# A change to a kernel

A Trainium2 kernel in raw Bass. Each change is traced through the code before it is run; then its result is given, and at the end why.

## The inputs

From the reference program:

~~~python
D_MODEL = 2048
BATCH = 1
SEQ = 256
DEPTH = 1
CHUNK = 64
NORM_EPS = 1e-6
RWKV_HEAD_DIM = 64
RWKV_HEADS = D_MODEL // RWKV_HEAD_DIM
RWKV_DECAY_LORA = 96
RWKV_AAA_LORA = 96
RWKV_GATE_LORA = 256
RWKV_GN_EPS = 64e-5
GDN_HEAD_DIM = 128
GDN_HEADS = D_MODEL // GDN_HEAD_DIM
GDN_CONV = 4
D_FF = -(-8 * D_MODEL // (3 * 256)) * 256
RWKV_SPLITS = (D_MODEL, D_MODEL, D_MODEL, RWKV_DECAY_LORA, RWKV_AAA_LORA, RWKV_GATE_LORA)
RWKV_COLS = sum(RWKV_SPLITS)
IN_SPLITS = (RWKV_COLS, 3 * D_MODEL, D_MODEL, GDN_HEADS, GDN_HEADS, D_MODEL, D_MODEL)
IN_COLS = sum(IN_SPLITS)
kernel_name = 'hybrid_rwkv7_gdn_sandwich_block'
_drawn_inputs = setup_inputs
def setup_inputs(seed: int = 0) -> dict:
    key = jax.random.key(seed)
    ks = jax.random.split(key, 26)
    L, D = DEPTH, D_MODEL
    nrm = lambda kk, shape, s: s * jax.random.normal(kk, shape, jnp.float32)
    gain = lambda kk, shape: 1.0 + nrm(kk, shape, 0.05)
    dt = jnp.exp(jax.random.uniform(ks[21], (L, GDN_HEADS), jnp.float32, math.log(1e-3), math.log(1e-1)))
    return {
        'x': nrm(ks[0], (BATCH, SEQ, D), 1.0),
        'norm_mix_pre': gain(ks[1], (L, D)),
        'norm_mix_post': gain(ks[2], (L, D)),
        'norm_ffn_pre': gain(ks[3], (L, D)),
        'norm_ffn_post': gain(ks[4], (L, D)),
        'w_in': nrm(ks[5], (L, D, IN_COLS), D ** -0.5),
        'rwkv_mix': jax.random.uniform(ks[6], (L, RWKV_COLS), jnp.float32),
        'rwkv_w0': jnp.linspace(-5.0, 1.0, D, dtype=jnp.float32)[None, :] + nrm(ks[7], (L, D), 0.1),
        'rwkv_w2': nrm(ks[8], (L, RWKV_DECAY_LORA, D), 0.1 * RWKV_DECAY_LORA ** -0.5),
        'rwkv_a0': nrm(ks[9], (L, D), 0.1),
        'rwkv_a2': nrm(ks[10], (L, RWKV_AAA_LORA, D), 0.1 * RWKV_AAA_LORA ** -0.5),
        'rwkv_g2': nrm(ks[11], (L, RWKV_GATE_LORA, D), RWKV_GATE_LORA ** -0.5),
        'rwkv_k_k': 0.85 + nrm(ks[12], (L, D), 0.05),
        'rwkv_k_a': gain(ks[13], (L, D)),
        'rwkv_r_k': nrm(ks[14], (L, RWKV_HEADS, RWKV_HEAD_DIM), 0.1),
        'rwkv_ln_w': gain(ks[15], (L, D)),
        'rwkv_ln_b': nrm(ks[16], (L, D), 0.02),
        'gdn_conv_w': nrm(ks[17], (L, GDN_CONV, 3 * D), GDN_CONV ** -0.5),
        'gdn_a_log': jnp.log(jax.random.uniform(ks[18], (L, GDN_HEADS), jnp.float32, 1.0, 16.0)),
        'gdn_dt_bias': dt + jnp.log(-jnp.expm1(-dt)),
        'gdn_norm_w': gain(ks[19], (L, GDN_HEAD_DIM)),
        'w_out': nrm(ks[20], (L, D, D), D ** -0.5),
        'ffn_w_gate': nrm(ks[22], (L, D, D_FF), D ** -0.5),
        'ffn_w_up': nrm(ks[23], (L, D, D_FF), D ** -0.5),
        'ffn_w_down': nrm(ks[24], (L, D_FF, D), D_FF ** -0.5),
    }
def setup_inputs(seed=0):
    import zlib
    import numpy as np
    out = dict(_drawn_inputs(seed))
    spreads = {}
    factors = {'rwkv_w2': 8.0, 'rwkv_k_k': 4.411, 'rwkv_ln_b': 5.102}
    for name, (base, spread) in spreads.items():
        noise = np.random.default_rng([zlib.crc32(name.encode()), seed]).standard_normal(out[name].shape)
        drawn = base * np.exp(spread * noise) if base else spread * noise
        out[name] = jnp.asarray(drawn.astype(out[name].dtype))
    for name, factor in factors.items():
        out[name] = (out[name] * factor).astype(out[name].dtype)
    return out
~~~

## The kernel

This version passes the check below. Parts that the changes do not touch are left out, as marked.

~~~python
from contextlib import ExitStack
import math
import numpy as np
import concourse.bass as bass
from concourse import mybir
F32 = mybir.dt.float32
F32R = mybir.dt.float32r
I32 = mybir.dt.int32
ALU = mybir.AluOpType
ACT = mybir.ActivationFunctionType
AX = mybir.AxisListType
P = 128
D = 2048
T = 256
NT = T // P
KC = D // P
NU = D // P
CH = 64
RH = 64
BK = 32
# ... lines 21 to 23 left out
LORA_W, LORA_A, LORA_G = 96, 96, 256
# ... lines 25 to 29 left out
NORM_EPS = 1e-6
GN_EPS = 64e-5
KAPPA = math.exp(-0.5)
PW = 384
QU = 24
QL = 16
LW = 480
OW = (344, 344, 344, 344, 336, 336)
OAT = (0, 344, 688, 1032, 1376, 1712)
OP = len(OW)
# ... lines 40 to 42 left out
QBUF = 4
LEAD = 2
FIRST = 18
(MIX_R, MIX_K, MIX_V, W0, A0, K_K, K_A, R_K) = range(8)
TAP = (8, 11, 16, 19)
NORM1, NORM2 = 14, 15
OMM, OKA, HW0, HA0 = 22, 25, 26, 27
NPAR = 28
class Steps:
    def __init__(self, sem, names):
        self.sem, self.names, self.n, self.next = sem, list(names), len(names), 0
        assert len(set(names)) == len(names)
    def at(self, name):
        assert self.names[self.next] == name, (name, self.names[self.next])
        self.next = (self.next + 1) % self.n
        return 1
    def after(self, name, unit=0, lag=0):
        return unit * self.n + (self.names.index(name) + 1 - lag * self.n)
    def step(self, name, ins):
        ins.then_inc(self.sem, self.at(name))
def rsqrt_names(tag):
    return [f"{tag}{i}" for i in range(11)]
def rsqrt(nc, dve, done, tag, unit, y, v, t, lag=0):
    names = iter(rsqrt_names(tag))
    def step(ins):
        name = next(names)
        done.step(name, ins)
        dve.wait_ge(done.sem, done.after(name, unit, lag))
    step(nc.vector.tensor_scalar(y.bitcast(I32), v.bitcast(I32), -0.5, 1597463007.0, ALU.mult, ALU.add))
    step(nc.vector.tensor_scalar(v, v, -0.5, None, ALU.mult))
    for _ in range(3):
        step(nc.vector.tensor_tensor(t, y, y, ALU.mult))
        step(nc.vector.tensor_tensor(t, t, v, ALU.mult))
        step(nc.vector.scalar_tensor_tensor(y, t, 1.5, y, ALU.add, ALU.mult))
def root_names(tag, columns):
    return [f"{tag}{k}{c}" for k in ("y", "v", "t0", "z0", "t1", "z1", "t2", "z2") for c in range(columns)]
def root(nc, dve, done, tag, y, v, w):
    columns = y.shape[1]
    def after(name):
        dve.wait_ge(done.sem, done.after(name))
    def at(x, c):
        return x[:, c:c + 1]
    for c in range(columns):
        done.step(f"{tag}y{c}", nc.vector.tensor_scalar(at(y, c).bitcast(I32), at(v, c).bitcast(I32), -0.5, 1597463007.0,
                                                        ALU.mult, ALU.add))
    for c in range(columns):
        done.step(f"{tag}v{c}", nc.vector.tensor_scalar(at(w, c), at(v, c), -0.5, None, ALU.mult))
    for i in range(3):
        for c in range(columns):
            after(f"{tag}z{i - 1}{c}" if i else f"{tag}v{c}")
            done.step(f"{tag}t{i}{c}", nc.vector.scalar_tensor_tensor(at(v, c), at(y, c), at(w, c), at(y, c),
                                                                      ALU.mult, ALU.mult))
        for c in range(columns):
            after(f"{tag}t{i}{c}")
            done.step(f"{tag}z{i}{c}", nc.vector.scalar_tensor_tensor(at(y, c), at(v, c), 1.5, at(y, c), ALU.add, ALU.mult))
    for c in range(columns):
        after(f"{tag}z2{c}")
def build(nc, a, out):
    with ExitStack() as ctx:
        def sb(name, shape, dt=F32, c=ctx):
            return c.enter_context(nc.sbuf_tensor(name, shape, dt))
        def sem(name):
            return ctx.enter_context(nc.semaphore(name))
        ps = ctx.enter_context(nc.psum_tensor("ps", [P, 8, 512], F32))
        xh = sb("xh", [P, KC, T], F32R)
        xl = sb("xl", [P, KC, T], F32R)
        ident = sb("ident", [P, P])
        par = sb("par", [P, NPAR, NU])
        par2 = par[:].rearrange("p a b -> p (a b)")
        keep = sb("keep", [P, KC, T])
        mixT = keep
        stage = sb("stage", [P, 3 * 8 * PW])
        hi_all = sb("hi_all", [P, QBUF * 2 * PW], F32R)
        lo_all = sb("lo_all", [P, QBUF * 2 * PW], F32R)
        early = sb("early", [P, 3 * D])
        x1 = early[:, 0:2 * D].rearrange("p (t n) -> p t n", t=NT)
        row = early[:, 2 * D:3 * D]
        ssy = sb("ssy", [P, NT, OP])
        late = sb("late", [P, 17 * T])
        scaled = late[:, 0:2 * D].rearrange("p (t n) -> p t n", t=NT)
        part = keep[:].rearrange("p a b -> p (a b)").rearrange("p (t n) -> p t n", t=NT)
        weights_in = [sem(f"weights_in{i}") for i in range(3)]
# ... lines 125 to 131 stand in the diff
        front_sem = [sem(f"{e}_front") for e in ("pe", "act", "dve", "pool")]
        back_sem = [sem(f"{e}_back") for e in ("pe", "act", "dve", "pool")]
        lora_in, gate_in, lnw_in, lnb_in = sem("lora_in"), sem("gate_in"), sem("lnw_in"), sem("lnb_in")
        w_in3 = a["w_in"][0].rearrange("(kc p) n -> p kc n", p=P)
        mix_ctx = ctx.enter_context(ExitStack())
        def mb(name, shape, dt=F32):
            return sb(name, shape, dt, mix_ctx)
        raw = [stage[:, 8 * PW * i:8 * PW * (i + 1)].rearrange("p (k n) -> p k n", k=8) for i in range(3)]
        pu = mb("pu", [P, NT, 3 * PW])
        hi, lo = ([x[:, 2 * PW * i:2 * PW * (i + 1)].rearrange("p (k n) -> p k n", k=2) for i in range(QBUF)]
                  for x in (hi_all, lo_all))
        tlw = mb("tlw", [LORA_W, T])
        tla = mb("tla", [LORA_A, T])
        tlg = mb("tlg", [P, 2, T])
        bg = mb("bg", [P, NT, 2, NU])
        up_masks = mb("up_masks", [P, 2, P])
        strict_up = up_masks[:, 0, :]
        cum_up = up_masks[:, 1, :]
        strict_lo = mb("strict_lo", [P, P])
        fold2 = mb("fold2", [P, 2, CH])
        lev = mb("lev", [P, 5, BK])
        eye = mb("eye", [P, BK])
        ones = mb("ones", [P, 1])
        halves = mb("halves", [P, 1])
        headsel = mb("headsel", [P, 2])
        eps4 = mb("eps4", [P, 4])
        st_scale = mb("st_scale", [P, 6])
# ... lines 159 to 164 stand in the diff
            if j == 1:
                return [COL_QKV + u * P, COL_QKV + D + u * P, COL_QKV + 2 * D + u * P]
            return [COL_Z + u * P, COL_GATE + u * P, COL_GATE + D + u * P]
        def load_unit_weights(sp, u):
            for i in range(6):
                j, half = i // 2, i % 2
                fill = 4 + i
                sp.wait_ge(lo_ready, 24 * u + (4 * fill - 8))
                for seg, col in enumerate(columns(j, u)):
                    sp.dma_start(raw[fill % 3][:, :, seg * P:(seg + 1) * P],
# ... lines 175 to 186 left out
        def split_hi(act, u, q):
            fill = q // 4 + (0 if u is None else 4)
            arrived = 48 * (fill // 3 + 1)
            act.wait_ge(weights_in[fill % 3], arrived if u is None else 96 * u + arrived)
            if not (u is None and q < QBUF):
                act.wait_ge(quantum_done, count(u, q + 1 - QBUF))
            nc.scalar.activation(split_of(hi, u, q), raw_quantum(u, q), ACT.Copy).then_inc(hi_ready, 1)
        def split_lo(dve, u, q):
            dve.wait_ge(hi_ready, count(u, q + 1))
            nc.vector.tensor_tensor(split_of(lo, u, q), raw_quantum(u, q),
                                    split_of(hi, u, q).bitcast(F32), ALU.subtract).then_inc(lo_ready, 1)
        def product(o, kc, t, high, low):
            xs = slice(t * P, (t + 1) * P)
# ... lines 200 to 202 left out
        def project(pe, u, q):
            j = q // 8
            if q % 8 == 0 and not (isinstance(u, int) and u + j == 0):
                pe.wait_ge(pass_out, 3 * u + (2 + j))
            pe.wait_ge(lo_ready, count(u, q + 1))
            for k in range(2):
                for t in range(NT):
                    last = product(ps[:, 6 + t, 0:PW], 2 * (q % 8) + k, t, hi[q % QBUF][:, k, :], lo[q % QBUF][:, k, :])
            last.then_inc(quantum_done, 1)
        def project_lora(pe, q):
            pe.wait_ge(lo_ready, count(None, q + 1))
            for t in range(NT):
                last = product(ps[:, 4 + t, 0:LW], q, t, split_of(hi, None, q), split_of(lo, None, q))
            last.then_inc(quantum_done, 1)
# ... lines 217 to 223 stand in the diff
        mixed_hi, mixed_lo = sem("mixed_hi"), sem("mixed_lo")
        out_sum, out_square, out_scaled = sem("out_sum"), sem("out_square"), sem("out_scaled")
        x1_in, row_in = sem("x1_in"), sem("row_in")
        w_out3 = a["w_out"][0].rearrange("(kc p) n -> p kc n", p=P)
        junk_out = mb("junk_out", [P, OW[0]])
        def out_pass(n):
            return n // OG if n < OQ else n - OQ
        def out_columns(n):
            p = out_pass(n)
            return slice(OAT[p], OAT[p] + OW[p])
# ... lines 234 to 252 left out
        def load_out_weights(sp):
            for j in range(2 * OP + 2):
                sp.wait_ge(lo_ready, QALL + out_last(j - 3) + 1 if j >= 3 else 24 * (NU - 1) + (4 * (10 + j) - 8))
                to = out_raw(j)
                if j < 2 * OP:
                    k0, cs = 8 * (j % 2), slice(OAT[j // 2], OAT[j // 2] + OW[j // 2])
                    for k1, k2 in ((0, 3), (3, 6), (6, 8)) if j % 2 == 0 else ((0, 2), (2, 4), (4, 6)):
                        sp.dma_start(to[:, k1:k2, :], w_out3[:, k0 + k1:k0 + k2, cs]).then_inc(weights_in[(4 + j) % 3], 16)
                else:
                    c0 = (0, OAT[4])[j - 2 * OP]
# ... lines 263 to 265 left out
        def out_hi(act, n):
            j = out_fill(n)
            act.wait_ge(weights_in[(4 + j) % 3], 96 * NU + 48 * ((4 + j) // 3 + 1))
            act.wait_ge(quantum_done, QALL + (n + 1 - QBUF))
            nc.scalar.activation(hi[n % QBUF][:, :, 0:OW[out_pass(n)]], out_quantum(n), ACT.Copy).then_inc(hi_ready, 1)
# ... lines 271 to 281 left out
        def out_pe(pe, n, bank, kc0, first):
            pe.wait_ge(lo_ready, QALL + n + 1)
            w = OW[out_pass(n)]
            for k in range(2):
                kc = kc0 + k
                for t in range(NT):
                    xs, o = slice(t * P, (t + 1) * P), ps[:, bank + t, 0:w]
# ... lines 289 to 293 left out
        def out_part_pe(pe, n):
            p, g = out_pass(n), n % OG
            if g == 0:
                pe.wait_ge(pass_out, 3 * NU + 2 + (p if p < 3 else p - 1))
            pe.wait_ge(mixed_lo, g + 1)
            out_pe(pe, n, part_bank(p), 2 * g, g == 0)
        def out_last_pe(pe, p):
            if p == 0:
                pe.wait_ge(mixed_lo, OG + 2)
            pe.wait_ge(pass_out, 3 * NU + 2 + min(p + 5, OP))
# ... lines 304 to 306 left out
        def take_part(act, p):
            act.wait_ge(quantum_done, QALL + OG * (p + 1))
            b = part_bank(p)
            nc.scalar.activation(part[:, :, OAT[p]:OAT[p] + OW[p]], ps[:, b:b + NT, 0:OW[p]], ACT.Copy).then_inc(pass_out, 1)
        def mix_hi(act, g):
            act.wait_ge(quantum_done, count(NU - 1, 17 + g))
            nc.scalar.activation(xh[:, 2 * g:2 * g + 2, :], mixT[:, 2 * g:2 * g + 2, :], ACT.Copy).then_inc(mixed_hi, 1)
# ... lines 314 to 317 left out
        def out_sum_dve(dve, p):
            dve.wait_ge(quantum_done, QALL + OQ + p + 1)
            dve.wait_ge(pass_out, 3 * NU + 2 + p + 1)
            cs, b = slice(OAT[p], OAT[p] + OW[p]), last_bank(p)
            nc.vector.tensor_tensor(part[:, :, cs], part[:, :, cs], ps[:, b:b + NT, 0:OW[p]], ALU.add).then_inc(out_sum, 1)
        def out_scale_dve(dve, p):
# ... lines 324 to 326 left out
            cs = slice(OAT[p], OAT[p] + OW[p])
            nc.vector.tensor_tensor(scaled[:, :, cs], part[:, :, cs], row[:, cs].unsqueeze(1).to_broadcast([P, NT, OW[p]]),
                                    ALU.mult).then_inc(out_scaled, 1)
        def out_square_act(act, p):
            act.wait_ge(out_sum, p + 1)
            for t in range(NT):
                if p + t:
                    act.wait_ge(out_square, NT * p + t)
# ... lines 335 to 347 stand in the diff
                    pe.wait_ge(read_out.sem, read_out.after(f"lo{g - 4}"))
                for k in range(2):
                    for t in range(NT):
                        last = nc.tensor.transpose(ps[:, bank + g % 4, k * T + t * P:k * T + (t + 1) * P],
                                                   src[:, t, (2 * g + k) * P:(2 * g + k + 1) * P], ident[:])
                done.step(f"x{g}", last)
        def transpose_x_act(act, done, turned, weight, groups=G8, bank=0):
            for g in groups:
                act.wait_ge(turned.sem, turned.after(f"x{g}"))
                for k in range(2):
                    kc = 2 * g + k
                    last = nc.scalar.activation(xh[:, kc, :], ps[:, bank + g % 4, k * T:(k + 1) * T], ACT.Copy,
                                                scale=par[:, weight, kc:kc + 1])
                done.step(f"hi{g}", last)
        def transpose_x_dve(dve, done, high, weight, groups=G8, bank=0):
            for g in groups:
                dve.wait_ge(high.sem, high.after(f"hi{g}"))
                for k in range(2):
                    kc = 2 * g + k
                    last = nc.vector.scalar_tensor_tensor(
                        xl[:, kc, :], ps[:, bank + g % 4, k * T:(k + 1) * T], par[:, weight, kc:kc + 1],
                        xh[:, kc, :].bitcast(F32), ALU.mult, ALU.subtract)
                done.step(f"lo{g}", last)
        CB = 512
# ... lines 372 to 386 left out
        def stage_hi(act, n, b, src, ahead=1):
            if not (isinstance(n, int) and n <= ahead):
                act.wait_ge(ffn_used, n - ahead)
            nc.scalar.activation(whi[b], src, ACT.Copy).then_inc(ffn_hi, 1)
        def stage_lo(dve, n, b, src):
            dve.wait_ge(ffn_hi, n + 1)
            nc.vector.tensor_tensor(wlo[b], src, whi[b].bitcast(F32), ALU.subtract).then_inc(ffn_lo, 1)
        def stage_mm(pe, n, b, left_hi, left_lo, o, first, tokens=range(NT)):
            pe.wait_ge(ffn_lo, n + 1)
            for k in range(2):
                for t in tokens:
                    xs = slice(t * P, (t + 1) * P)
# ... lines 399 to 410 left out
        def load_lora(eng, u):
            eng.dma_start(w2s[:], a["rwkv_w2"][0][:, bass.ds(u * P, P)]).then_inc(lora_in, 16)
            eng.dma_start(a2s[:], a["rwkv_a2"][0][:, bass.ds(u * P, P)]).then_inc(lora_in, 16)
        def load_gate(eng, u):
            g2 = a["rwkv_g2"][0].rearrange("(k p) n -> p k n", p=P)
            eng.dma_start(g2s[:], g2[:, :, bass.ds(u * P, P)]).then_inc(gate_in, 16)
        def load_lnw(eng, u):
            eng.dma_start(lnw[:], a["rwkv_ln_w"][0][bass.ds(u * P, P)].partition_broadcast(P)).then_inc(lnw_in, 16)
        def load_lnb(eng, u):
            eng.dma_start(lnb[:], a["rwkv_ln_b"][0][bass.ds(u * P, P)].partition_broadcast(P)).then_inc(lnb_in, 16)
        N_SMALL = 7
        N_ROWS = 14
        with ExitStack() as c1:
            def tb(name, shape, dt=F32):
                return sb(name, shape, dt, c1)
            xt = tb("xt", [P, NT, D])
# ... lines 427 to 433 stand in the diff
            lomm = tb("lomm", [P, 4])
            lf = tb("lf", [P, 4, T])
            alog = tb("alog", [P, NU])
            dtb = tb("dtb", [P, NU])
            sp1 = tb("sp1", [P, NT, NU])
            sp2 = tb("sp2", [P, NT, NU])
            wide = tb("wide", [P, P])
            lora_cols = ((0, LORA_W), (LORA_W, LORA_A), (LORA_W + LORA_A, P), (LORA_W + LORA_A + P, P))
            def rows(v):
                return v.rearrange("(u p) -> u p", p=P)
            mix = a["rwkv_mix"][0]
# ... lines 445 to 460 stand in the diff
                    made = [0]
                    def chain(ins):
                        made[0] += 1
                        ins.then_inc(masks_made, 1)
                        pool.wait_ge(masks_made, made[0])
                    def keep(tile, pattern, base, cm, op=ALU.is_ge, fill=0.0):
                        chain(nc.gpsimd.affine_select(out=tile, in_=tile, compare_op=op, fill=fill, base=base,
# ... lines 468 to 473 stand in the diff
                        chain(nc.gpsimd.memset(tile, 1.0))
                        keep(chunks(tile), [[CH, 2], [1, CH]], base, -1)
                        keep(chunks(tile), [[-CH, 2], [0, CH]], 0, 1)
                    chain(nc.gpsimd.memset(strict_lo[:], 1.0))
                    keep(chunks(strict_lo[:]), [[-CH, 2], [-1, CH]], -1, 1)
                    keep(chunks(strict_lo[:]), [[CH, 2], [0, CH]], CH - 1, -1)
                    chain(nc.gpsimd.tensor_tensor(fold2[:], up_masks[:, :, 0:CH], up_masks[:, :, CH:P], ALU.add))
                    def fold(dst, tile):
                        chain(nc.gpsimd.tensor_tensor(dst, tile[:, 0:BK], tile[:, BK:2 * BK], ALU.add))
                        for q in (2, 3):
                            chain(nc.gpsimd.tensor_tensor(dst, dst, tile[:, BK * q:BK * q + BK], ALU.add))
                    for i in range(5):
                        m = 1 << i
                        nb = P // (2 * m)
                        v = wide[:].rearrange("p (b e j) -> p b e j", e=2, j=m)
                        chain(nc.gpsimd.memset(wide[:], 0.0))
                        chain(nc.gpsimd.memset(v[:, :, 0, :], 1.0))
                        keep(v[:, :, 0, :], [[-2 * m, nb], [0, m]], -m, 1)
# ... lines 492 to 498 stand in the diff
                    keep(headsel[:, 1:2], [[0, 1]], -RH, 1)
                    chain(nc.gpsimd.memset(restart[:], 1.0))
                    chain(nc.gpsimd.memset(restart[:].rearrange("p (c j) -> p c j", j=CH)[:, :, 0:1], 0.0))
                    nc.gpsimd.memset(eps4[:, 0:2], 1e-6)
                    nc.gpsimd.memset(eps4[:, 2:4], 4e-6)
                    nc.gpsimd.memset(st_scale[:, 0:4], 1.0 / RH)
                    nc.gpsimd.memset(st_scale[:, 4:6], 1.0 / P)
                    nc.gpsimd.memset(st_eps[:, 0:4], GN_EPS)
                    nc.gpsimd.memset(st_eps[:, 4:6], NORM_EPS)
# ... lines 508 to 552 stand in the diff
                    act.wait_ge(D_.sem, D_.after("lomm3"))
                    for i, (_, n) in enumerate(lora_cols):
                        A.step(f"un{i}", nc.scalar.activation(
                            lf[0:n, i, :], ps[0:n, i // 2, (i % 2) * T:(i % 2 + 1) * T], ACT.Copy,
                            scale=lomm[0:n, i:i + 1]))
                    split_hi(act, 0, 6)
                    act.wait_ge(D_.sem, D_.after("shift3"))
                    A.step("tlw", nc.scalar.activation(tlw[:], lf[0:LORA_W, 0, :], ACT.Tanh))
                    A.step("tla", nc.scalar.activation(tla[:], lf[0:LORA_A, 1, :], ACT.Copy))
                    A.step("tlg", nc.scalar.activation(tlg[:], lf[:, 2:4, :], ACT.Tanh, scale=0.5))
                    act.wait_ge(pass_out, 2)
                    A.step("beta", nc.scalar.activation(bg[:, :, 0, :], lp[:, :, 448:464], ACT.Tanh, scale=0.5))
                    A.step("alog", nc.scalar.activation(alog[:], alog[:], ACT.Exp))
# ... lines 566 to 568 left out
                    act.wait_ge(D_.sem, D_.after("yabs"))
# ... lines 570 to 572 left out
                    for q in range(10, FIRST + LEAD):
                        split_hi(act, 0, q)
                        if q == 17:
                            take_out(act, 0, 1)
                @block.vector
                def _(dve):
                    A, D_, Pe = pre_act, pre_dve, pre_pe
# ... lines 580 to 612 stand in the diff
                    for i, (_, n) in enumerate(lora_cols):
                        src = ps[0:n, i // 2, (i % 2) * T:(i % 2 + 1) * T]
                        step(f"shift{i}", nc.vector.scalar_tensor_tensor(
                            lf[0:n, i, 1:T], src[:, 0:T - 1], lmix[0:n, i:i + 1], lf[0:n, i, 1:T],
                            ALU.mult, ALU.add))
                    split_lo(dve, 0, 6)
# ... lines 619 to 621 left out
                    step("y", nc.vector.tensor_tensor(sp2[:], lp[:, :, 464:480],
                                                      dtb[:].unsqueeze(1).to_broadcast([P, NT, NU]), ALU.add))
                    step("ymax", nc.vector.tensor_scalar(sp1[:], sp2[:], 0.0, -2.0, ALU.max, ALU.mult))
                    step("yabs", nc.vector.tensor_tensor(sp1[:], sp1[:], sp2[:], ALU.add))
                    for q in range(7, 11):
                        split_lo(dve, 0, q)
                    dve.wait_ge(A.sem, A.after("ln"))
                    step("sp", nc.vector.scalar_tensor_tensor(sp2[:], sp2[:], 0.0, sp1[:], ALU.max, ALU.add))
                    step("g", nc.vector.scalar_tensor_tensor(
                        bg[:, :, 1, :], sp2[:], -1.0, alog[:].unsqueeze(1).to_broadcast([P, NT, NU]),
                        ALU.mult, ALU.mult))
                    for q in range(11, FIRST + LEAD):
                        split_lo(dve, 0, q)
# ... lines 635 to 650 stand in the diff
                    for i, (c0, n) in enumerate(lora_cols):
                        for t in range(NT):
                            last = nc.tensor.transpose(
                                ps[0:n, i // 2, (i % 2) * T + t * P:(i % 2) * T + (t + 1) * P],
                                lp[:, t, c0:c0 + n], ident[:])
                    Pe.step("lora", last)
                    for q in range(4, FIRST):
                        project(pe, 0, q)
        with ExitStack() as c2:
            def tb(name, shape, dt=F32):
                return sb(name, shape, dt, c2)
# ... lines 662 to 695 left out
            xs = tb("xs", [P, 6, BK])
# ... lines 697 to 711 left out
            rs = tb("rs", [P, 6])
# ... lines 713 to 740 left out
            E, A, V, G = (Steps(m, names) for m, names in zip(front_sem, (pe_names, act_names, dve_names, pool_names)))
# ... lines 742 to 756 left out
                def after(steps, name):
                    wait(pe, steps, name, u, lag)
# ... lines 759 to 807 left out
            def turn_pe(pe, u, lag):
                wait(pe, VB, "mix", u, lag)
# ... lines 810 to 812 left out
            def mix_pe(pe, u, prev, more):
# ... lines 814 to 825 left out
                def after(steps, name):
                    wait(pe, steps, name, u)
                pe.wait_ge(pass_out, pass_columns(u, 1))
# ... lines 829 to 1015 left out
            def mix_act(act, u, prev, more):
# ... lines 1017 to 1032 left out
                def after(steps, name):
                    wait(act, steps, name, u)
# ... lines 1035 to 1132 left out
                for b, even in enumerate(QUADS[0::2]):
                    fn(f"xf{b}", xt_[even, :, QUADS[1]], ps[even, 2, T:T + 6 * BK].rearrange("p (a j) -> p a j", a=6),
                       scale=-1.0)
# ... lines 1136 to 1173 left out
                def after(steps, name):
                    wait(dve, steps, name, u, lag)
# ... lines 1176 to 1197 left out
                def after(steps, name):
                    wait(dve, steps, name, u, lag)
# ... lines 1200 to 1240 left out
            def mix_dve(dve, u, prev, more):
# ... lines 1242 to 1258 left out
                def after(steps, name):
                    wait(dve, steps, name, u)
# ... lines 1261 to 1270 left out
                def conv(j, i, x, bank, at):
# ... lines 1272 to 1407 left out
                if prev:
                    wait(dve, VB, "mix", u, 1)
# ... lines 1410 to 1447 left out
                def after(steps, name):
                    wait(pool, steps, name, u)
# ... lines 1450 to 1482 left out
            with nc.Block() as block:
                @block.sync
                def _(sp):
# ... lines 1486 to 1488 left out
                    wait(sp, V, "xi", NU - 1)
                    wait(sp, E, "g", NU - 1)
                    wait(sp, A, "kd1", NU - 1)
                    sp.dma_start(x1, a["x"][0].rearrange("(t p) n -> p t n", p=P)).then_inc(x1_in, 16)
                    sp.dma_start(row, a["norm_mix_post"][0].partition_broadcast(P)).then_inc(row_in, 16)
                    for f, split in enumerate((OQ, OQ + 4, OQ + 4, OQ + OP)):
                        sp.wait_ge(lo_ready, QALL + split)
                        load_ffn(sp, 0, f)
                @block.gpsimd
                def _(pool):
# ... lines 1499 to 1505 left out
                def _(act):
# ... lines 1507 to 1512 left out
                def _(dve):
# ... lines 1514 to 1519 left out
                def _(pe):
# ... lines 1521 to 1547 left out
        A = Steps(sem("ffn_act"), [f"hi{g}" for g in G8] + ["ss0", "ss1"])
        V = Steps(sem("ffn_dve"), ["sum", "var"] + root_names("p", NT) + ["x0", "x1"]
# ... lines 1550 to 1553 left out
        E = Steps(sem("ffn_pe"), [f"x{g}" for g in G8])
# ... lines 1555 to 1563 left out
        with nc.Block() as block:
            @block.sync
            def _(sp):
                for f in range(4, 8):
                    sp.wait_ge(ffn_lo, 2 * f - 6)
                    load_ffn(sp, 0, f)
                sp.dma_start(row, a["norm_ffn_post"][0].partition_broadcast(P)).then_inc(row2_in, 16)
                with sp.Fori(1, FB) as jb:
                    for f in range(8):
                        sp.wait_ge(ffn_lo, jb * QF + 2 * f - 6)
                        load_ffn(sp, jb, f)
                def load_down(j, s, split):
                    sp.wait_ge(ffn_lo, split)
                    src = wd[j] if isinstance(j, int) else wd[bass.ds(j, 1)].rearrange("o p k n -> p (o k) n")
# ... lines 1578 to 1584 left out
                for t in range(NT):
                    for h in (1, 0):
                        sp.wait_ge(V.sem, V.after(f"y{t}{h}"))
                        cs = slice(h * D // 2, (h + 1) * D // 2)
                        sp.dma_start(out[0][t * P:(t + 1) * P, cs], y2[:, t, cs]).then_inc(result_out, 16)
                sp.wait_ge(result_out, 64)
            @block.scalar
            def _(act):
# ... lines 1593 to 1599 left out
                def block_act(jb, first):
                    for q in range(QF):
# ... lines 1602 to 1610 left out
                        if first and q in (6, 7):
                            for t in (q - 6,):
                                act.wait_ge(V.sem, V.after("x7"))
                                if t:
                                    act.wait_ge(A.sem, A.after("ss0"))
                                A.step(f"ss{t}", nc.scalar.activation(scaled[:, 0, :], x2[:, t, :], ACT.Square,
                                                                      accum_out=ssx[:, t:t + 1]))
# ... lines 1618 to 1629 left out
                def down_act(j, s, n, landed, order=range(NB)):
# ... lines 1631 to 1634 left out
                    nc.scalar.activation(hh[s][:], hidT[:, bass.ds(j * 2, 2), :], ACT.Copy).then_inc(left_hi, 1)
# ... lines 1636 to 1647 left out
                nc.scalar.activation(hh[1][:], hidT[:, 2 * JD - 2:2 * JD, :], ACT.Copy).then_inc(left_hi, 1)
                act.wait_ge(down_in[1], 8 * JD)
                for b in LAST_B:
                    if b < 2:
                        act.wait_ge(ffn_used, QE - b)
                    nc.scalar.activation(whi[b], down_quantum(1, b), ACT.Copy).then_inc(ffn_hi, 1)
# ... lines 1654 to 1661 left out
            def _(dve):
                def done(name):
                    dve.wait_ge(V.sem, V.after(name))
                def new_x(g):
                    cs = slice(2 * P * g, 2 * P * (g + 1))
# ... lines 1667 to 1678 left out
                def second_norm():
                    dve.wait_ge(A.sem, A.after("ss1"))
# ... lines 1681 to 1709 left out
                V.step("var", nc.vector.tensor_scalar(ssx[:], ssx[:], 1.0 / D, NORM_EPS, ALU.mult, ALU.add))
# ... lines 1711 to 1742 left out
                def weighted(t, b):
                    dve.wait_ge(down_square, NB * t + LAST_B.index(b) + 1)
                    cs = slice(CB * b, CB * b + CB)
                    V.step(f"w{t}{b}", nc.vector.tensor_tensor(y2[:, t, cs], ps[:, 2 * b + t, :], row[:, cs], ALU.mult))
                def result(t, h):
                    cs = slice(h * D // 2, (h + 1) * D // 2)
                    V.step(f"y{t}{h}", nc.vector.scalar_tensor_tensor(y2[:, t, cs], y2[:, t, cs], rr[:, t:t + 1], x2[:, t, cs],
                                                                     ALU.mult, ALU.add))
                for t in range(NT):
                    one = slice(t, t + 1)
# ... lines 1753 to 1764 left out
            def _(pe):
                def turn(jb):
                    pe.wait_ge(hidden_done, jb + 1)
                    for k in range(4):
                        for t in range(NT):
                            c0 = (k % 2) * T + t * P
# ... lines 1771 to 1773 left out
                def turn_x(g):
                    pe.wait_ge(V.sem, V.after(f"x{g}"))
                    transpose_x_pe(pe, E, x2, V, range(g, g + 1), 4)
                def block_pe(jb, first):
                    for q in range(QF):
# ... lines 1779 to 1783 left out
                        if first and q < 8:
                            for x in (range(2) if q == 0 else [q + 1] if q < 7 else []):
                                turn_x(x)
                            pe.wait_ge(V.sem, V.after(f"lo{q}"))
# ... lines 1788 to 1831 left out
~~~

## The check

Each version is built for the chip and then run in the instruction-level simulator with its race detector on. The run must end, and the outputs must be finite and agree with the reference within bounds. A version can fail by a data race, a semaphore race, a deadlock, NaN or inf, wrong values, a read of memory that it has not written, or a refusal by the build. The simulator fills memory that was never written with NaN and refuses most reads of bytes that still belong to an earlier tile.

## Change 1, to the kernel above

~~~diff
--- before.py
+++ after.py
@@ -125,7 +125,8 @@
         small_in = sem("small_in")
         rows_in = sem("rows_in")
         tiles = sem("tiles")
-        x_in = [sem(f"x_in{i}") for i in range(2)]
+        x_in = [sem(f"x_in{i}") for i in range(4)]
+        norm_in = sem("norm_in")
         masks_made = sem("masks_made")
         hi_ready, lo_ready = sem("hi_ready"), sem("lo_ready")
         quantum_done, pass_out = sem("quantum_done"), sem("pass_out")
@@ -159,6 +160,7 @@
         st_eps = mb("st_eps", [P, 6])
         restart = mb("restart", [P, T])
         gnw = mb("gnw", [P, P])
+        rx = mb("rx", [P, NT])
         def columns(j, u):
             if j == 0:
                 return [u * P, D + u * P, 2 * D + u * P]
@@ -217,7 +219,8 @@
         def take_out(act, u, j):
             act.wait_ge(quantum_done, count(u, 8 * (j + 1)))
             for t in range(NT):
-                last = nc.scalar.activation(pu[:, t, (j % 3) * PW:(j % 3 + 1) * PW], ps[:, 6 + t, 0:PW], ACT.Copy)
+                last = nc.scalar.activation(pu[:, t, (j % 3) * PW:(j % 3 + 1) * PW], ps[:, 6 + t, 0:PW], ACT.Copy,
+                                            scale=rx[:, t:t + 1])
             last.then_inc(pass_out, 1)
         def pass_columns(u, j):
             return 3 * u + (3 + j)
@@ -335,13 +338,12 @@
                 nc.scalar.activation(junk_out[:, 0:OW[p]], part[:, t, OAT[p]:OAT[p] + OW[p]], ACT.Square,
                                      accum_out=ssy[:, t, p:p + 1]).then_inc(out_square, 1)
         G8 = range(KC // 2)
-        pre_dve = Steps(sem("pre_dve"), ["par", "var0"] + rsqrt_names("rs0_") + ["xs0", "var1"] + rsqrt_names("rs1_") + ["xs1"]
-                        + [f"lo{g}" for g in G8]
-                        + ["omm", "oka", "hw0", "ha0", "lomm0", "lomm1", "lomm2", "lomm3", "gnw"]
+        pre_dve = Steps(sem("pre_dve"), ["n1"] + [f"lo{g}" for g in range(6)] + ["par", "par_", "lo6", "omm", "oka", "hw0", "ha0", "lo7"]
+                        + ["lomm0", "lomm1", "lomm2", "lomm3", "gnw", "var"] + root_names("rx", NT)
                         + ["shift0", "shift1", "shift2", "shift3", "tlg", "beta", "y", "ymax", "yabs", "sp", "g"])
-        pre_act = Steps(sem("pre_act"), ["ss0", "ss1"] + [f"hi{g}" for g in G8]
+        pre_act = Steps(sem("pre_act"), ["first"] + [f"hi{g}" for g in range(7)] + ["ss0", "hi7", "ss1"]
                         + ["un0", "un1", "un2", "un3", "tlw", "tla", "tlg", "beta", "alog", "exp", "ln"])
-        pre_pe = Steps(sem("pre_pe"), ["par"] + [f"x{g}" for g in G8] + ["lora"])
+        pre_pe = Steps(sem("pre_pe"), ["n1"] + [f"x{g}" for g in range(6)] + ["par", "x6", "x7", "lora"])
         def transpose_x_pe(pe, done, src, read_out, groups=G8, bank=0):
             for g in groups:
                 if g >= 4:
@@ -427,7 +429,7 @@
             junk = tb("junk", [P, D])
             prow = [tb(f"prow{i}", [P, P]) for i in range(3)]
             ss = tb("ss", [P, NT])
-            rx = tb("rx", [P, NT])
+            nrow = junk[0:KC, 0:P]
             rt = tb("rt", [P, NT])
             lp = tb("lp", [P, NT, 480])
             lmix = tb("lmix", [P, 4])
@@ -445,16 +447,49 @@
             with nc.Block() as block:
                 @block.sync
                 def _(sp):
-                    for t in range(NT):
-                        sp.dma_start(xt[:, t, :], a["x"][0][t * P:(t + 1) * P, :]).then_inc(x_in[t], 16)
+                    vecs = [mix[0:D], mix[D:2 * D], mix[2 * D:3 * D], a["rwkv_w0"][0], a["rwkv_a0"][0],
+                            a["rwkv_k_k"][0], a["rwkv_k_a"][0], a["rwkv_r_k"][0].rearrange("h n -> (h n)")]
+                    conv = a["gdn_conv_w"][0]
+                    def load_rows():
+                        sp.dma_start(prow[1][96:112, :], rows(a["norm_mix_pre"][0])).then_inc(rows_in, 16)
+                        sp.dma_start(prow[1][112:128, :], rows(a["norm_ffn_pre"][0])).then_inc(rows_in, 16)
+                        for i in range(2):
+                            sp.dma_start(prow[1][48 * i:48 * i + 48, :], rows(conv[i])).then_inc(rows_in, 16)
+                            sp.dma_start(prow[2][48 * i:48 * i + 48, :], rows(conv[2 + i])).then_inc(rows_in, 16)
+                        for i, v in enumerate(vecs):
+                            sp.dma_start(prow[0][16 * i:16 * i + 16, :], rows(v)).then_inc(rows_in, 16)
+                    def load_small():
+                        with nc.allow_non_contiguous_dma(reason="a few hundred single values"):
+                            for i, (c0, n) in enumerate(lora_cols):
+                                sp.dma_start(lmix[0:n, i:i + 1],
+                                             mix[3 * D + c0:3 * D + c0 + n].rearrange("(p a) -> p a", a=1)
+                                             ).then_inc(small_in, 16)
+                        sp.dma_start(alog[:], a["gdn_a_log"][0].partition_broadcast(P)).then_inc(small_in, 16)
+                        sp.dma_start(dtb[:], a["gdn_dt_bias"][0].partition_broadcast(P)).then_inc(small_in, 16)
+                        sp.dma_start(gnw[:], a["gdn_norm_w"][0].partition_broadcast(P)).then_inc(small_in, 16)
+                        load_lora(sp, 0)
+                        load_gate(sp, 0)
+                        load_lnw(sp, 0)
+                        load_lnb(sp, 0)
+                    def load_x(c):
+                        cs = slice(512 * c, 512 * c + 512)
+                        sp.dma_start(xt[:, :, cs], a["x"][0][:, cs].rearrange("(t p) n -> p t n", p=P)).then_inc(x_in[c], 16)
+                    load_x(0)
                     for fill in range(4):
+                        if fill == 1:
+                            load_x(1)
+                        if fill == 2:
+                            load_x(2)
+                            load_x(3)
                         if fill >= 3:
+                            load_rows()
                             sp.wait_ge(lo_ready, 4 * fill - 8)
                         for at, col, n in ((0, COL_LORA, 224), (224, COL_LORA + 224, 224), (448, COL_BETA, 32)):
                             to = raw[fill % 3].rearrange("p a b -> p (a b)")[:, 0:4 * LW]
                             sp.dma_start(to.rearrange("p (k n) -> p k n", k=4)[:, :, at:at + n],
                                          w_in3[:, 4 * fill:4 * fill + 4, col:col + n]
                                          ).then_inc(weights_in[fill % 3], 16)
+                    load_small()
                     load_unit_weights(sp, 0)
                 @block.gpsimd
                 def _(pool):
@@ -468,6 +503,7 @@
                                                       pattern=pattern, channel_multiplier=cm))
                     def chunks(tile):
                         return tile.rearrange("p (b j) -> p b j", j=CH)
+                    chain(nc.gpsimd.memset(ones[:], 1.0))
                     chain(nc.gpsimd.memset(ident[:], 0.0))
                     keep(ident[:], [[-1, P]], 0, 1, ALU.not_equal, 1.0)
                     for tile, base in ((cum_up, 0), (strict_up, -1)):
@@ -492,7 +528,6 @@
                         keep(v[:, :, 0, :], [[2 * m, nb], [0, m]], 2 * m - 1, -1)
                         fold(lev[:, i, :], wide)
                     fold(eye[:], ident)
-                    chain(nc.gpsimd.memset(ones[:], 1.0))
                     chain(nc.gpsimd.memset(halves[:], 0.5))
                     chain(nc.gpsimd.memset(headsel[:], 1.0))
                     keep(headsel[:, 0:1], [[0, 1]], RH - 1, -1)
@@ -508,45 +543,31 @@
                 @block.scalar
                 def _(act):
                     A, D_, Pe = pre_act, pre_dve, pre_pe
-                    vecs = [mix[0:D], mix[D:2 * D], mix[2 * D:3 * D], a["rwkv_w0"][0], a["rwkv_a0"][0],
-                            a["rwkv_k_k"][0], a["rwkv_k_a"][0], a["rwkv_r_k"][0].rearrange("h n -> (h n)")]
-                    act.dma_start(prow[1][96:112, :], rows(a["norm_mix_pre"][0])).then_inc(rows_in, 16)
-                    act.dma_start(prow[1][112:128, :], rows(a["norm_ffn_pre"][0])).then_inc(rows_in, 16)
-                    conv = a["gdn_conv_w"][0]
-                    for i in range(2):
-                        act.dma_start(prow[1][48 * i:48 * i + 48, :], rows(conv[i])).then_inc(rows_in, 16)
-                        act.dma_start(prow[2][48 * i:48 * i + 48, :], rows(conv[2 + i])).then_inc(rows_in, 16)
-                    for i, v in enumerate(vecs):
-                        act.dma_start(prow[0][16 * i:16 * i + 16, :], rows(v)).then_inc(rows_in, 16)
-                    for t in range(NT):
-                        act.wait_ge(x_in[t], 16)
+                    act.dma_start(nrow, rows(a["norm_mix_pre"][0])).then_inc(norm_in, 16)
+                    act.wait_ge(masks_made, 1)
+                    A.step("first", nc.scalar.activation(rt[:, 0:1], ones[:], ACT.Square))
+                    def squares(t):
                         if t:
                             act.wait_ge(A.sem, A.after("ss0"))
-                        A.step(f"ss{t}", nc.scalar.activation(junk[:], xt[:, t, :], ACT.Square,
-                                                              accum_out=ss[:, t:t + 1]))
-                    for q in range(QBUF):
-                        split_hi(act, None, q)
-                    transpose_x_act(act, A, Pe, NORM1)
-                    split_hi(act, None, QBUF)
-                    with nc.allow_non_contiguous_dma(reason="a few hundred single values"):
-                        for i, (c0, n) in enumerate(lora_cols):
-                            act.dma_start(lmix[0:n, i:i + 1],
-                                          mix[3 * D + c0:3 * D + c0 + n].rearrange("(p a) -> p a", a=1)
-                                          ).then_inc(small_in, 16)
-                    act.dma_start(alog[:], a["gdn_a_log"][0].partition_broadcast(P)).then_inc(small_in, 16)
-                    act.dma_start(dtb[:], a["gdn_dt_bias"][0].partition_broadcast(P)).then_inc(small_in, 16)
-                    act.dma_start(gnw[:], a["gdn_norm_w"][0].partition_broadcast(P)).then_inc(small_in, 16)
-                    for q in range(5, QL):
-                        split_hi(act, None, q)
-                    load_lora(act, 0)
-                    load_gate(act, 0)
-                    load_lnw(act, 0)
-                    load_lnb(act, 0)
+                        else:
+                            for c in range(4):
+                                act.wait_ge(x_in[c], 16)
+                        A.step(f"ss{t}", nc.scalar.activation(junk[:], xt[:, t, :], ACT.Square, accum_out=ss[:, t:t + 1]))
+                    for g in G8:
+                        if g == 0:
+                            act.wait_ge(D_.sem, D_.after("n1"))
+                        transpose_x_act(act, A, Pe, NORM1, (g,))
+                        for q in (2 * g, 2 * g + 1):
+                            split_hi(act, None, q)
+                        if g >= 6:
+                            squares(g - 6)
                     for q in range(2):
                         split_hi(act, 0, q)
                     act.wait_ge(quantum_done, QL)
                     for t in range(NT):
-                        nc.scalar.activation(lp[:, t, :], ps[:, 4 + t, 0:LW], ACT.Copy).then_inc(pass_out, 1)
+                        act.wait_ge(D_.sem, D_.after(f"rxz2{t}"))
+                        nc.scalar.activation(lp[:, t, :], ps[:, 4 + t, 0:LW], ACT.Copy, scale=rx[:, t:t + 1]
+                                             ).then_inc(pass_out, 1)
                     for q in range(2, 6):
                         split_hi(act, 0, q)
                     act.wait_ge(Pe.sem, Pe.after("lora"))
@@ -580,33 +601,29 @@
                     def step(name, ins):
                         D_.step(name, ins)
                         dve.wait_ge(D_.sem, D_.after(name))
-                    dve.wait_ge(Pe.sem, Pe.after("par"))
-                    step("par", nc.vector.tensor_copy(par2[:, 0:352], ps[:, 7, 0:352]))
-                    for t in range(NT):
-                        one = slice(t, t + 1)
-                        dve.wait_ge(A.sem, A.after(f"ss{t}"))
-                        step(f"var{t}", nc.vector.tensor_scalar(ss[:, one], ss[:, one], 1.0 / D, NORM_EPS, ALU.mult, ALU.add))
-                        rsqrt(nc, dve, D_, f"rs{t}_", 0, rx[:, one], ss[:, one], rt[:, one])
-                        D_.step(f"xs{t}", nc.vector.tensor_scalar(xt[:, t, :], xt[:, t, :], rx[:, one], None, ALU.mult))
-                    split_lo(dve, None, 0)
-                    transpose_x_dve(dve, D_, A, NORM1)
-                    for q in range(1, 6):
-                        split_lo(dve, None, q)
-                    for q in (6, 7, 8):
-                        split_lo(dve, None, q)
-                    for name, src, dst, num, f0, f1 in (("omm", MIX_R, OMM, 3, -1.0, 1.0), ("oka", K_A, OKA, 1, -1.0, 1.0),
-                                                        ("hw0", W0, HW0, 1, 0.5, 0.0), ("ha0", A0, HA0, 1, 0.5, 0.0)):
-                        step(name, nc.vector.tensor_scalar(par[:, dst:dst + num, :], par[:, src:src + num, :], f0, f1,
-                                                           ALU.mult, ALU.add))
-                    for q in (9, 10, 11):
-                        split_lo(dve, None, q)
+                    dve.wait_ge(Pe.sem, Pe.after("n1"))
+                    step("n1", nc.vector.tensor_copy(par[:, NORM1, :], ps[:, 7, 3 * P:3 * P + KC]))
+                    for g in G8:
+                        transpose_x_dve(dve, D_, A, NORM1, (g,))
+                        for q in (2 * g, 2 * g + 1):
+                            split_lo(dve, None, q)
+                        if g == 5:
+                            dve.wait_ge(Pe.sem, Pe.after("par"))
+                            for name, cs in (("par", slice(0, NORM1 * NU)), ("par_", slice((NORM1 + 1) * NU, 352))):
+                                step(name, nc.vector.tensor_copy(par2[:, cs], ps[:, 7, cs]))
+                        if g == 6:
+                            for name, src, dst, num, f0, f1 in (("omm", MIX_R, OMM, 3, -1.0, 1.0), ("oka", K_A, OKA, 1, -1.0, 1.0),
+                                                                ("hw0", W0, HW0, 1, 0.5, 0.0), ("ha0", A0, HA0, 1, 0.5, 0.0)):
+                                step(name, nc.vector.tensor_scalar(par[:, dst:dst + num, :], par[:, src:src + num, :], f0, f1,
+                                                                   ALU.mult, ALU.add))
                     dve.wait_ge(small_in, 16 * N_SMALL)
                     for i, (_, n) in enumerate(lora_cols):
                         step(f"lomm{i}", nc.vector.tensor_scalar(lomm[0:n, i:i + 1], lmix[0:n, i:i + 1], -1.0, 1.0,
                                                                  ALU.mult, ALU.add))
                     step("gnw", nc.vector.tensor_scalar(gnw[:], gnw[:], 0.25, None, ALU.mult))
-                    for q in range(12, QL):
-                        split_lo(dve, None, q)
+                    dve.wait_ge(A.sem, A.after("ss1"))
+                    step("var", nc.vector.tensor_scalar(ss[:], ss[:], 1.0 / D, NORM_EPS, ALU.mult, ALU.add))
+                    root(nc, dve, D_, "rx", rx[:], ss[:], rt[:])
                     for q in range(6):
                         split_lo(dve, 0, q)
                     dve.wait_ge(A.sem, A.after("un3"))
@@ -635,16 +652,27 @@
                 @block.tensor
                 def _(pe):
                     A, D_, Pe = pre_act, pre_dve, pre_pe
-                    pe.wait_ge(masks_made, 2)
-                    pe.wait_ge(rows_in, 16 * N_ROWS)
-                    for i, nr in enumerate((P, P, 96)):
-                        last = nc.tensor.transpose(ps[:, 7, P * i:P * i + nr], prow[i][0:nr, :], ident[0:nr, 0:nr])
-                    Pe.step("par", last)
-                    pe.wait_ge(D_.sem, D_.after("xs1"))
-                    transpose_x_pe(pe, Pe, xt, D_)
-                    for q in range(QL):
-                        pe.wait_ge(D_.sem, D_.after(f"lo{q // 2}"))
-                        project_lora(pe, q)
+                    pe.wait_ge(masks_made, 3)
+                    pe.wait_ge(norm_in, 16)
+                    Pe.step("n1", nc.tensor.transpose(ps[:, 7, 3 * P:3 * P + KC], nrow, ident[0:KC, 0:KC]))
+                    def turn_x(g):
+                        if g % 2 == 0:
+                            pe.wait_ge(x_in[g // 2], 16)
+                        transpose_x_pe(pe, Pe, xt, D_, (g,))
+                    turn_x(0)
+                    for g in G8:
+                        if g + 1 < KC // 2:
+                            turn_x(g + 1)
+                        for q in (2 * g, 2 * g + 1):
+                            pe.wait_ge(D_.sem, D_.after(f"lo{g}"))
+                            project_lora(pe, q)
+                        if g == 4:
+                            pe.wait_ge(D_.sem, D_.after("n1"))
+                            pe.wait_ge(rows_in, 16 * N_ROWS)
+                            for i, nr in enumerate((P, P, 96)):
+                                last = nc.tensor.transpose(ps[:, 7, P * i:P * i + nr], prow[i][0:nr, :], ident[0:nr, 0:nr])
+                            Pe.step("par", last)
+                    pe.wait_ge(D_.sem, D_.after("par_"))
                     for q in range(4):
                         project(pe, 0, q)
                     pe.wait_ge(pass_out, 2)
~~~

### Trace

1. The hunks in order.
 - Semaphores: `x_in` grows from 2 to 4, and `norm_in` is new.
 - `rx` [P, NT] moves from the first phase (`tb`) to `mb`.
 - `take_out` gains `scale=rx[:, t:t + 1]`.
 - The step lists `pre_dve`, `pre_act` and `pre_pe` are rewritten.
 - `nrow` is a view `junk[0:KC, 0:P]`.
 - Sync: x arrives in four 512-column chunks, and the parameter rows, small values, lora, gate and ln loads move here from the scalar queue.
 - Gpsimd: the `ones` memset moves to the front.
 - Scalar: an `nrow` DMA, `first`, a per-group interleave of transposed x and quanta, the squares at groups 6 and 7, and `lp` scaled by `rx`.
 - Vector: `n1`, an interleave, a split `par`/`par_`, then `var` and `root`.
 - Tensor: an `n1` transpose into bank 7 columns 384 to 399, interleaved turns and lora products, and `par` after group 4.

2. `Steps.at` asserts that the order of issue matches the list.
 - Vector issues `n1`, lo0 to lo5, `par`, `par_` (g == 5, after its splits), lo6, `omm`, `oka`, `hw0`, `ha0` (g == 6), lo7, lomm0 to 3, `gnw`, `var`, then the root steps y0 y1 v0 v1 t00 t01 z00 z01 and so on. `root_names("rx", 2)` lists the same order, and the name waited on, `f"rxz2{t}"`, exists.
 - Scalar issues `first`, hi0 to hi6, ss0, hi7, ss1. This equals its list.
 - Tensor issues `n1`, x0, then x1 to x5 in iterations 0 to 4, `par` at the end of iteration 4, x6, x7, `lora`. This equals its list. No assertion fires.

3. Do the mask counts still fit? The first chain is now `ones` (1), then the ident memset (2), then the ident select (3). Scalar waits for 1 before reading `ones`; tensor waits for 3 before using `ident`. Each chain waits for its own count, and the total number of chains is unchanged. Both waits are exact.

4. `nrow`: who writes and who overwrites? `act.dma_start(nrow, ...).then_inc(norm_in, 16)` writes 16 rows of 128, and tensor waits for 16. The transpose takes [16,128] with a [16,16] identity and writes [128,16], which matches `ps[:, 7, 3 * P:3 * P + KC]`. Later `squares(0)` overwrites all of `junk`. Scalar has by then passed `D_.after("n1")`, and vector's `n1` follows `Pe.after("n1")`, so both the DMA write and the tensor read precede the overwrite.

5. x chunks. `load_x(c)` fills columns 512c to 512c+511 for both token tiles. Group g reads columns 256g to 256g+255, and tensor waits `x_in[g // 2]` at even g: chunk 0 for groups 0 and 1, chunk 3 for groups 6 and 7. The squares wait on all four. Nothing writes `xt` afterwards, since the in-place scaling is gone.

6. Could the interleave deadlock?
 - Scalar group 0 needs `n1` and x0. Tensor issues x0 and x1 before its first product wait. Vector makes lo0 and quanta 0 and 1; tensor then does quanta 0 and 1.
 - Middle, g = 4: tensor issues x5 after waiting for lo1, then waits lo4 and `lo_ready` 9 and 10. Scalar's group 4 needs x4 (issued in iteration 3 after lo0) and, for quantum 9, `quantum_done` 6, which came in iteration 2. It proceeds.
 - `par` at the end of iteration 4 needs `rows_in` 224. Sync issues those 14 loads (2+4+8) before its only prior blocking wait, `lo_ready` 4. Vector's wait for `par` sits after group 5's splits; tensor needs only group 4 to reach it.
 - Last: quantum 15 needs `quantum_done` 12, made in iteration 5. It closes.

7. After the loop: vector waits `small_in` 112 (4 + 3 loads). Sync issues `load_small` after fill 3, whose wait is `lo_ready` 4, met after group 1. Vector then waits ss1, which scalar issues after group 7 with no wait beyond ss0. Scalar takes unit quanta 0 and 1, waits `quantum_done` 16 and then the root. Vector's root needs none of these. Tensor's unit quanta 0 to 3 need lo and hi of those quanta, which scalar splits after `lp`. Scalar quanta 4 and 5 need tensor's quanta 0 and 1. Tensor then waits `pass_out` 2, already issued. No cycle.

8. Banks. Lora accumulates in banks 4 and 5 while turns use banks 0 to 3; the Trainium skill's PSUM page makes `first_mm` clear only its own bank, so interleaving the turns cannot disturb the lora sums. Turn g on bank g % 4 waits lo{g-4}, which follows hi{g-4}, so vector's and scalar's reads of one bank are also ordered. Bank 7: `par` transposes wait for vector's `n1` read, and `project(0, 0)` follows the wait on `par_`. The later lora transposes use banks 0 and 1 after lo7. No collision is left.

9. `par` coverage. `n1` writes entries 224 to 239. `par` writes 0 to 223 and `par_` 240 to 351. prow[1] rows 96 to 111 land at columns 224 to 239, so the skipped span is the same norm. `omm` through `ha0` come after both and wait their own steps. Groups 0 to 7 read only entry 14 earlier. No NaN.

10. The root: does it read what is settled? `var` waits ss1, which counts ss0 too, and waits for itself. y and v read `ss`; v writes `rt`. `first` wrote `rt[:, 0:1]` on scalar, but it is step 1 of the same counter, so ss1 orders it. t0 overwrites `ss` column c after waiting v{c}, which counts both y steps and v{c}. Each z waits its t, and each next t its z. `root` ends by waiting both z2 columns. The waits the Vector page demands for a same-engine read after write are present.

11. Is postponing the scale valid? xh and xl now hold x times the norm weight, unscaled per token. A product puts tokens on the output partitions, so `rx[:, t:t + 1]` scales each token's row, and the projection is linear. Both consumers carry it: `lp` for lora, beta and decay, `pu` through `take_out`. The lora shift reads transposes of `lp`, already scaled. Later `xh` is refilled by `mix_hi`. A reader of the projection in banks 6 and 7 other than `take_out` would sit in lines left out; the printed ones show none.

12. Is `rx` ready and alive? Scalar waits `rxz2{t}` before `lp`, and every printed `take_out` follows on scalar. `rx` lives in `mix_ctx`, so the second phase does not reuse its bytes. It adds 8 bytes per partition there; the total cannot be formed. A [P, 1] scale on `Copy` is a legal per-partition operand on the ScalarE page.

13. Moved loads: lora, gate, lnw and lnb keep their semaphores and counts; only the queue differs. Later waits on them are left out, but the totals are unchanged.

14. No fault survives. The riskiest new access is the `rx` read in `lp` and `take_out`, closed by `act.wait_ge(D_.sem, D_.after(f"rxz2{t}"))`; the next is reuse of `junk`, closed by the wait on `n1`. The remaining doubt is the omitted lines and SBUF room for 8 bytes. A pass is forecast.

Verdict before the run: it passes the check (chance of passing: 88 in 100).

### Result

The version passed the check. It also gave the right result on a Trainium2 chip.

## Why change 1 passed

A near version failed with a data race:

~~~text
RaceCondition: Single-core race (core 0)
WRITE(par) without proper synchronization with prior op READ(par) which is DVE instruction #22, but this WRITE is only synchronized with DVE instructions through #21.
Prior Instruction I-453 : DVE TensorScalarPtr wait:S[pre_act]>=7 out=[dt.float32r@xl_set+2560:[[4096, 128], [1, 256]]] in=[dt.float32@ps_set+512:[[4096, 128], [1, 256]], dt.float32@par_set+234:[[448, 128], [1, 1]], dt.float32@xh_set+2560:[[4096, 128], [1, 256]]] op0=AluOpType.mult reverse0=False op1=AluOpType.subtract reverse1=False apply_transpose=False is_tensor_scalar_addr=False is_scalar_tensor_tensor=True is_tensor_tensor_scan=False negate_second_output=False 
[cut]
~~~

From that version to this one:

~~~diff
--- before.py
+++ after.py
@@ -339,5 +339,5 @@
                                      accum_out=ssy[:, t, p:p + 1]).then_inc(out_square, 1)
         G8 = range(KC // 2)
-        pre_dve = Steps(sem("pre_dve"), ["n1"] + [f"lo{g}" for g in range(6)] + ["par", "lo6", "omm", "oka", "hw0", "ha0", "lo7"]
+        pre_dve = Steps(sem("pre_dve"), ["n1"] + [f"lo{g}" for g in range(6)] + ["par", "par_", "lo6", "omm", "oka", "hw0", "ha0", "lo7"]
                         + ["lomm0", "lomm1", "lomm2", "lomm3", "gnw", "var"] + root_names("rx", NT)
                         + ["shift0", "shift1", "shift2", "shift3", "tlg", "beta", "y", "ymax", "yabs", "sp", "g"])
@@ -610,5 +610,6 @@
                         if g == 5:
                             dve.wait_ge(Pe.sem, Pe.after("par"))
-                            step("par", nc.vector.tensor_copy(par2[:, 0:352], ps[:, 7, 0:352]))
+                            for name, cs in (("par", slice(0, NORM1 * NU)), ("par_", slice((NORM1 + 1) * NU, 352))):
+                                step(name, nc.vector.tensor_copy(par2[:, cs], ps[:, 7, cs]))
                         if g == 6:
                             for name, src, dst, num, f0, f1 in (("omm", MIX_R, OMM, 3, -1.0, 1.0), ("oka", K_A, OKA, 1, -1.0, 1.0),
@@ -672,5 +673,5 @@
                                 last = nc.tensor.transpose(ps[:, 7, P * i:P * i + nr], prow[i][0:nr, :], ident[0:nr, 0:nr])
                             Pe.step("par", last)
-                    pe.wait_ge(D_.sem, D_.after("par"))
+                    pe.wait_ge(D_.sem, D_.after("par_"))
                     for q in range(4):
                         project(pe, 0, q)
~~~

The easiest place to break is parameter entry 14 (`NORM1`), columns 224 to 239. It is filled early by `n1`, then read by vector's `lo{g}` and as scalar's `scale=par[:, weight, kc:kc + 1]`, while the remaining parameters arrive after group 5. The slices `slice(0, NORM1 * NU)` and `slice((NORM1 + 1) * NU, 352)` write 0 to 223 and 240 to 351, so no late copy touches a byte being read.

The near version copied `par2[:, 0:352]`. The message's reader, I-453, takes `par_set+234`: 224 + 10, so kc 10, the first instruction of `lo5`. Vector's count agrees: `n1` is 1, groups 0 to 4 make 20, so this one is #22. The copy waits only for `Pe.after("par")`. Those transposes follow lora quantum 9, whose split is #21, exactly the message's bound. No wait before the copy covers #22.

The rule, as the message applies it here, is that a later Vector write still needs a wait or an explicit drain that covers the earlier Vector read, though both are on the same engine. Splitting the copy removes the overlap, and `D_.after("par_")` holds `project` until bank 7's second copy is read. Before the change, the whole `par` copy finished before the first transpose of `xt`. The near version would rewrite the same norm values; its effect on a chip was not run.

The trace in hindsight. One detail of step 7 is false: scalar splits unit quanta 0 and 1 before `lp`, and quanta 2 to 5 after it, so its sentence that 0 to 3 are split after `lp` holds for 2 and 3 alone. Its conclusion, that there is no cycle, stands. Step 9 came closest to deciding it: it recounted 224 to 239, 0 to 223 and 240 to 351, and saw that the late copies skip the norm. It closed that as coverage against NaN, and never asked whether a late write could meet `lo5`'s reads or scalar's reads of entry 14, so the real danger was avoided in the code but not argued. Step 14 named `rx` and `junk` as the riskiest accesses instead. Steps 11, 12 and 13 leaned on left-out readers, an unformed space total and unseen waits; the pass settles these for the simulator, and the reported chip run gave the right result.

To carry over. When part of a table is loaded early so that readers can start and the rest is copied in later, check that the later copy leaves out the early part or waits for its last reader, even when both are on the same engine and the bytes are equal.
